# Two-layer hybrid-attention transformer trunk with RMS norms and convolutional gated feed-forward

A Trainium2 kernel in Tile, and a series of changes to it. Each change is traced through the code, then its result is given.

The trunk keeps the residual stream in eight SBUF tiles `X` and its norm-scaled high and low parts in `XH` and `XL`, so each projection from them is formed on the tensor engine as three float32r matmuls per chunk into PSUM. layer0 runs four stick-breaking pairs and four compressed, gated softmax pairs, layer1 runs eight softmax pairs with a forget bias, and each layer is followed by `ffn`. `drive` interleaves the code of an attention generator with the projections for the next pair, while the scalar and vector engines evacuate PSUM, split results and compute exponentials. Pools `xp`, `cp` and `wp` live for the whole trunk, and `qp`, `ap` and `c0` or `c1` live for one layer. Semaphores are derived from the tile accesses, and slots within a tag are reused when the earlier tile's accessors are done.

## The inputs

The reference program's inputs, by name, type and shape:

~~~text
x: float32 [1, 512, 1024]
attn_norm: float32 [2, 1024]
ffn_norm: float32 [2, 1024]
ev_w_in: float32 [1, 1024, 2840]
ev_cmp_pos_k: float32 [1, 32, 64]
ev_cmp_pos_v: float32 [1, 32, 64]
ev_cmp_w_k: float32 [1, 2048, 64]
ev_cmp_w_v: float32 [1, 2048, 64]
ev_w_out: float32 [1, 1024, 1024]
od_w_in: float32 [1, 1024, 3088]
od_b_f: float32 [1, 16]
od_w_out: float32 [1, 1024, 1024]
ffn_w_in: float32 [2, 1024, 5632]
ffn_conv_w: float32 [2, 3, 2816]
ffn_conv_b: float32 [2, 2816]
ffn_w_out: float32 [2, 2816, 1024]
final_norm: float32 [1024]
~~~

## The kernel

This version passes the check below.

~~~python
import math
from contextlib import ExitStack
import numpy as np
import concourse.bass as bass
import concourse.tile as tile
from concourse import mybir
from concourse._compat import with_exitstack
F32 = mybir.dt.float32
F32R = mybir.dt.float32r
BF = mybir.dt.bfloat16
AF = mybir.ActivationFunctionType
ALU = mybir.AluOpType
AX = mybir.AxisListType
PSUM = bass.MemoryType.PSUM
P = 128
SEQ = 512
D = 1024
NK = D // P
NF = 22
NB = SEQ // P
NEG = -1.0e30
EPS = 1e-6
ECLAMP = float(2.0 ** 57)
POFF = {0: 0, 1: 512, 3: 896, 2: 1024}
EOFF = [0, 128, 384, 768]
G0 = [0, 256, 512]
L0V = [256, 256, 280]
L1V = [272, 256, 256, 256]
def drive(*gens):
    items = [[g, n, 0] for g, n in gens]
    while items:
        items.sort(key=lambda t: t[2] / t[1])
        it = items[0]
        try:
            next(it[0])
            it[2] += 1
        except StopIteration:
            items.remove(it)
def chain(*gs):
    for g in gs:
        yield from g
@with_exitstack
def trunk(ctx, tc, A):
    nc = tc.nc
    pe, act, dve, pool, sp = nc.tensor, nc.scalar, nc.vector, nc.gpsimd, nc.sync
    EP = ctx.enter_context
    cp = EP(tc.tile_pool(name="cp", bufs=1))
    xp = EP(tc.tile_pool(name="xp", bufs=1))
    wp = EP(tc.tile_pool(name="wp", bufs=2))
    pp = EP(tc.tile_pool(name="pp", bufs=2, space=PSUM))
    def mm(out, l, r, st, sp_):
        pe.matmul(out, l, r, start=st, stop=sp_)
    X = [xp.tile([P, SEQ], F32, name=f"x{c}") for c in range(NK)]
    XH = [xp.tile([P, SEQ], F32R, name=f"xh{c}") for c in range(NK)]
    XL = [xp.tile([P, SEQ], F32R, name=f"xl{c}") for c in range(NK)]
    ng = cp.tile([P, 5, NK], F32, name="ng")
    sp.dma_start(ng, A["ng"])
    for c in range(NK):
        sp.dma_start(X[c], A["x"][c])
    ident = cp.tile([P, P], F32, name="ident")
    identb = cp.tile([P, P], BF, name="identb")
    trib = cp.tile([P, P], BF, name="trib")
    mk = cp.tile([P, SEQ], F32, name="mk")
    ones = cp.tile([P, P], F32, name="ones")
    sp.dma_start(ident, A["ident"])
    sp.dma_start(mk, A["mk"])
    tri32 = wp.tile([P, P], F32, tag="tri32", bufs=1, name="tri32")
    sp.dma_start(tri32, A["tri"])
    sp.dma_start(ones, A["ones"])
    pool.tensor_copy(identb, ident)
    pool.tensor_copy(trib, tri32)
    conv = cp.tile([P, 2, NF, 4], F32, name="conv")
    sp.dma_start(conv, A["conv"])
    rstd = cp.tile([P, SEQ], F32, name="rstd")
    rtok = cp.tile([P, NB], F32, name="rtok")
    acc = cp.tile([P, SEQ], F32, name="acc")
    def weights(src, shape):
        w = wp.tile(shape, F32, tag="wraw", bufs=3, name="wraw")
        sp.dma_start(w, src)
        h = wp.tile(shape, F32R, tag="whi", bufs=2, name="whi")
        l = wp.tile(shape, F32R, tag="wlo", bufs=2, name="wlo")
        act.copy(h, w)
        dve.tensor_sub(l, w, h.bitcast(F32))
        return h, l
    def unit(src, use):
        h, l = weights(src, [P, NK, P])
        ps = pp.tile([P, SEQ], F32, tag="mm", bufs=3, name="mm")
        yield
        for k in range(NK):
            mm(ps, h[:, k], XH[k], k == 0, False)
            mm(ps, l[:, k], XH[k], False, False)
            mm(ps, h[:, k], XL[k], False, k == NK - 1)
            yield
        use(ps)
        yield
    def vgroup(srcs, n, use):
        ws = [weights(s, [P, NK // 2, n]) for s in srcs]
        yield
        for tb in range(NB):
            t = slice(tb * P, tb * P + P)
            ps = pp.tile([P, SEQ], F32, tag="mm", bufs=3, name="mm")
            for k in range(NK):
                h, l = ws[k // 4]
                o = ps[:, 0:n]
                mm(o, XH[k][:, t], h[:, k % 4], k == 0, False)
                mm(o, XH[k][:, t], l[:, k % 4], False, False)
                mm(o, XL[k][:, t], h[:, k % 4], False, k == NK - 1)
                if k % 4 == 3:
                    yield
            use(tb, ps)
            yield
    def feed(c, layer, final=False, hold=False):
        sq = wp.tile([P, SEQ], F32, tag="sq", bufs=2, name="sq")
        act.activation(sq, X[c], AF.Square)
        if c == 0:
            pool.tensor_copy(acc, sq)
        else:
            pool.tensor_add(acc, acc, sq)
        if not (final or hold):
            scale_x(c, layer)
    def scale_x(c, layer):
        g = ng[:, layer, c:c + 1]
        act.activation(XH[c], X[c], AF.Copy, scale=g)
        dve.scalar_tensor_tensor(XL[c], X[c], g, XH[c].bitcast(F32), op0=ALU.mult, op1=ALU.subtract)
    def feed_late(m, layer):
        feed(m, layer, hold=m >= NK - 2)
        if m == NK - 1:
            scale_x(NK - 2, layer)
            scale_x(NK - 1, layer)
    def inv_sqrt(r, ss, n):
        t = wp.tile([P, SEQ], F32, tag="sq", bufs=2, name="rs_t")
        u = wp.tile([P, SEQ], F32, tag="sq", bufs=2, name="rs_u")
        t, u = t[:, :n], u[:, :n]
        dve.tensor_scalar(t, ss, 1.0 / D, EPS, op0=ALU.mult, op1=ALU.add)
        act.activation(u, t, AF.Ln)
        act.activation(r, u, AF.Exp, scale=-0.5)
        dve.tensor_mul(u, r, r)
        dve.scalar_tensor_tensor(u, t, -0.5, u, op0=ALU.mult, op1=ALU.mult)
        dve.scalar_tensor_tensor(r, u, 1.5, r, op0=ALU.add, op1=ALU.mult)
    def norm_stats(tok):
        ps = pp.tile([P, SEQ], F32, tag="mm", bufs=3, name="mm")
        mm(ps, ones, acc, True, True)
        inv_sqrt(rstd, ps, SEQ)
        if tok:
            ps2 = pp.tile([P, SEQ], F32, tag="mm", bufs=3, name="mm")
            for tb in range(NB):
                mm(ps2[:, tb:tb + 1], acc[:, tb * P:tb * P + P], ones[:, 0:1], True, True)
            inv_sqrt(rtok, ps2[:, :NB], NB)
    for c in range(NK):
        feed(c, 0)
    def split_q(qp, qf, name, rows=(0, 64)):
        qh = qp.tile([P, SEQ], F32R, tag="st_h", bufs=1, name="st_h")
        ql = qp.tile([P, SEQ], F32R, tag="st_l", bufs=1, name="st_l")
        act.copy(qh, qf)
        dve.tensor_sub(ql, qf, qh.bitcast(F32))
        q = qp.tile([P, 2, SEQ], F32R, tag="q2", bufs=2, name=name)
        for hd in range(2):
            for d0, s in ((rows[hd], qh), (64 - rows[hd], ql)):
                sp.dma_start(q[d0:d0 + 64, hd].bitcast(F32), s[hd * 64:hd * 64 + 64].bitcast(F32))
        return q
    def split_k(qp, kf, tag, bufs):
        kh = qp.tile([P, SEQ], F32R, tag="st_h", bufs=1, name="st_h")
        kl = qp.tile([P, SEQ], F32R, tag=tag + "l", bufs=bufs, name=tag + "l")
        act.copy(kh, kf)
        dve.tensor_sub(kl, kf, kh.bitcast(F32))
        k2 = qp.tile([P, 2, SEQ], F32R, tag=tag, bufs=bufs, name=tag)
        for hd in range(2):
            for d0 in (0, 64):
                sp.dma_start(k2[d0:d0 + 64, hd].bitcast(F32), kh[hd * 64:hd * 64 + 64].bitcast(F32))
        return k2, kl
    def evac(qp, ps, scale):
        f = qp.tile([P, SEQ], F32, tag="qf", bufs=2, name="qf")
        if scale == 1.0:
            dve.tensor_mul(f, ps, rstd)
        else:
            dve.scalar_tensor_tensor(f, ps, scale, rstd, op0=ALU.mult, op1=ALU.mult)
        return f
    def put_v(vt, h0, nh, tb, ps, c0):
        src = ps[:, c0:c0 + nh * 64].rearrange("p (h d) -> p h d", d=64)
        r = rtok[:, tb:tb + 1]
        act.activation(vt[:, h0:h0 + nh, tb, 0:64], src, AF.Copy, scale=r)
        dve.scalar_tensor_tensor(vt[:, h0:h0 + nh, tb, 64:128], src, r,
                                 vt[:, h0:h0 + nh, tb, 0:64].bitcast(F32),
                                 op0=ALU.mult, op1=ALU.subtract)
    def scores(ps, i, q, hd, k2, kl, kd, more=None):
        w = P * (i + 1)
        t = slice(i * P, i * P + P)
        r0 = 64 * kd
        mm(ps[:, 0:w], q[:, hd, t], k2[:, kd, 0:w], True, False)
        mm(ps[:, 0:w], q[r0:r0 + 64, hd, t], kl[r0:r0 + 64, 0:w], False, more is None)
        if more is not None:
            more(ps, w, i)
    def pv(ap, e, vt, vh, o, first, last):
        ph = ap.tile([P, 1280], F32R, tag="ph", bufs=2, name="ph")
        pl = ap.tile([P, 1280], F32R, tag="pl", bufs=2, name="pl")
        for grp, (g0, g1) in (((0,), (0, 512)), ((1, 3), (512, 1024)), ((2,), (1024, 1280))):
            ps = pp.tile([P, SEQ], F32, tag="t", bufs=2, name="t")
            for j in grp:
                for i in range(j, NB):
                    o0 = POFF[j] - g0 + (i - j) * P
                    pe.transpose(ps[:, o0:o0 + P], e[:, EOFF[i] + j * P:EOFF[i] + j * P + P], ident)
            act.copy(ph[:, g0:g1], ps[:, 0:g1 - g0])
            dve.tensor_sub(pl[:, g0:g1], ps[:, 0:g1 - g0], ph[:, g0:g1].bitcast(F32))
            yield
        for n, j in enumerate((0, 1, 3, 2)):
            w = SEQ - j * P
            mm(o[:, j * P:SEQ], vt[:, vh, j], ph[:, POFF[j]:POFF[j] + w], first and n == 0, False)
            mm(o[:, j * P:SEQ], vt[:, vh, j], pl[:, POFF[j]:POFF[j] + w], False, last and n == 3)
            yield
    def out_head(ap, o, hd, of):
        a, b = (0, 64) if hd == 0 else (64, 0)
        tmp = wp.tile([P, SEQ], F32, tag="sq", bufs=2, name="otmp")
        act.copy(tmp[a:a + 64], o[b:b + 64])
        dve.tensor_add(of[a:a + 64], o[a:a + 64], tmp[a:a + 64])
    def out_pair(of, oh, ol, c):
        act.copy(oh[c], of)
        dve.tensor_sub(ol[c], of, oh[c].bitcast(F32))
    def softmax_head(ap, q, hd, k2, kl, vt, vh, o, first, last, kd, more=None, gate=None):
        e = ap.tile([P, 1280], F32, tag="e", bufs=2, name="e")
        nm = ap.tile([P, NB], F32, tag="nm", bufs=2, name="nm")
        dn = ap.tile([P, NB], F32, tag="dn", bufs=2, name="dn")
        for i in range(NB):
            w = P * (i + 1)
            ps = pp.tile([P, SEQ], F32, tag="s", bufs=2, name="s")
            scores(ps, i, q, hd, k2, kl, kd, more)
            ei = e[:, EOFF[i]:EOFF[i] + w]
            dve.tensor_tensor_reduce(ei, ps[:, 0:w], mk[:, 384 - P * i:512], scale=-1.0, scalar=3.0e38,
                                     op0=ALU.add, op1=ALU.min, accum_out=nm[:, i:i + 1])
            act.activation(ei, ei, AF.Exp, bias=nm[:, i:i + 1], scale=-1.0, accum_out=dn[:, i:i + 1])
            yield
        dve.reciprocal(dn, dn)
        if gate is not None:
            dve.tensor_mul(dn, dn, gate)
        for i in range(NB):
            ei = e[:, EOFF[i]:EOFF[i] + P * (i + 1)]
            pool.tensor_scalar(ei, ei, dn[:, i:i + 1], 1.0, op0=ALU.mult, op1=ALU.mult)
        yield
        yield from pv(ap, e, vt, vh, o, first, last)
    def sb_head(ap, q, hd, k2, kl, vt, vh, o):
        e = ap.tile([P, 1280], F32, tag="e", bufs=2, name="e")
        for i in range(NB):
            w = P * (i + 1)
            ps = pp.tile([P, SEQ], F32, tag="s", bufs=2, name="s")
            def more(ps, w, i):
                mm(ps[:, i * P:w], identb, trib, False, True)
            scores(ps, i, q, hd, k2, kl, hd, more=more)
            z = ps[:, 0:w]
            ei = e[:, EOFF[i]:EOFF[i] + w]
            lt = ap.tile([P, SEQ], F32, tag="lt", bufs=2, name="lt")
            l = lt[:, 0:w]
            act.activation(ei, z, AF.Exp)
            dve.tensor_scalar(ei, ei, ECLAMP, None, op0=ALU.min)
            act.activation(l, ei, AF.Ln, bias=1.0)
            dve.tensor_tensor(l, z, l, op=ALU.max)
            dve.tensor_tensor_scan(ei[:, ::-1], l[:, ::-1], l[:, ::-1], 0.0, op0=ALU.add, op1=ALU.bypass)
            dve.tensor_sub(ei, z, ei)
            act.activation(ei, ei, AF.Exp)
            yield
        yield
        yield from pv(ap, e, vt, vh, o, True, True)
    def proj_out(srcs, oh, ol, nl, use=None):
        n = len(oh)
        for m in range(NK):
            ps = pp.tile([P, SEQ], F32, tag="mm", bufs=3, name="mm")
            k = 0
            for (src, kn) in srcs(m):
                h, l = weights(src, [P, kn, P])
                for kk in range(kn):
                    mm(ps, h[:, kk], oh[k], k == 0, False)
                    mm(ps, l[:, kk], oh[k], False, False)
                    mm(ps, h[:, kk], ol[k], False, k == n - 1)
                    k += 1
                    yield
            dve.tensor_add(X[m], X[m], ps)
            if use is not None:
                use(m)
            yield
    def layer0():
        with ExitStack() as es:
            qp = es.enter_context(tc.tile_pool(name="qp0", bufs=2))
            ap = es.enter_context(tc.tile_pool(name="ap0", bufs=2))
            c0 = es.enter_context(tc.tile_pool(name="c0", bufs=1))
            rc = c0.tile([P, SEQ], F32, name="rc")
            rs = c0.tile([P, SEQ], F32, name="rs")
            sp.dma_start(rc, A["ropec"])
            sp.dma_start(rs, A["ropes"])
            OH = [c0.tile([P, SEQ], F32R, name=f"oh{c}") for c in range(NK - 2)] + XH[NK - 2:]
            OL = [c0.tile([P, SEQ], F32R, name=f"ol{c}") for c in range(NK - 2)] + XL[NK - 2:]
            gates = c0.tile([P, NB, 24], F32, name="gates")
            gate = c0.tile([P, 3, 8, NB], F32, name="gate")
            Q, K, VT = {}, {}, {}
            def rope(f):
                s = ap.tile([P, SEQ], F32, tag="lt", bufs=2, name="swp")
                pool.memset(s, 0.0)
                for b in (0, 64):
                    sp.dma_start(s[b:b + 8], f[b + 8:b + 16])
                    sp.dma_start(s[b + 8:b + 16], f[b:b + 8])
                u = ap.tile([P, SEQ], F32, tag="lt", bufs=2, name="rp")
                dve.tensor_mul(u, s, rs)
                dve.tensor_mul(f, f, rc)
                dve.tensor_add(f, f, u)
            def q_use(key, rp):
                def use(ps):
                    f = evac(qp, ps, 0.125)
                    if rp:
                        rope(f)
                    Q[key] = (split_q(qp, f, "q2", (64 * (key[1] // 2),) * 2 if rp else (0, 64)), f)
                return use
            def k_use(key, rp, tag, bufs):
                def use(ps):
                    f = evac(qp, ps, 1.0)
                    if rp:
                        rope(f)
                    K[key] = split_k(qp, f, tag, bufs)
                return use
            def v_use(key, nh):
                vt = ap.tile([P, nh, NB, P], F32R, tag="vt", bufs=2, name="vt")
                VT[key] = vt
                def use(tb, ps):
                    put_v(vt, 0, nh, tb, ps, 0)
                    if key == "n":
                        act.activation(gates[:, tb], ps[:, 256:280], AF.Exp, scale=nrt[:, tb:tb + 1])
                return use
            U = A["wu0"]
            def wv(g):
                a = A[f"wv0_{g}"]
                return [a[0], a[1]]
            def sb_pair(p):
                of = ap.tile([P, SEQ], F32, tag="of", bufs=1, name="of")
                for hd in range(2):
                    h = 2 * p + hd
                    o = pp.tile([P, SEQ], F32, tag="o", bufs=1, name="o")
                    yield from sb_head(ap, Q[p][0], hd, *K[p], VT[h // 4], h % 4, o)
                    out_head(ap, o, hd, of)
                    yield
                out_pair(of, OH, OL, p)
            nrt = c0.tile([P, NB], F32, name="nrt")
            gq = unit(U[0], q_use(0, False))
            next(gq)
            norm_stats(True)
            dve.tensor_scalar(nrt, rtok, -1.0, None, op0=ALU.mult)
            for _ in gq:
                pass
            drive((unit(U[4], k_use(0, False, "k2", 2)), 10))
            drive((vgroup(wv(0), 256, v_use(0, 4)), 13))
            T2 = {}
            def c_use(key):
                def use(ps):
                    f = evac(qp, ps, 1.0)
                    t2 = ap.tile([P, 2, SEQ], F32, tag="e", bufs=2, name="t2")
                    for g in range(2):
                        sp.dma_start(t2[0:64, g], f[g * 64:g * 64 + 64])
                        sp.dma_start(t2[64:128, g, 0:SEQ - 1], f[g * 64:g * 64 + 64, 1:SEQ])
                    pt = c0.tile([P, 16], F32, name="pos" + key)
                    sp.dma_start(pt, A["pos" + key])
                    wc = ap.tile([P, 16, 64], F32, tag="ph", bufs=2, name="wc")
                    sp.dma_start(wc, A["wc" + key])
                    gt = ap.tile([P, 16, 2, 31], F32, tag="pl", bufs=2, name="gt")
                    for g in range(2):
                        for half in range(2):
                            v = t2[:, g, half * 16:half * 16 + 496]
                            v = v.rearrange("p (c r two) -> p r c two", r=8, two=2)[:, :, :, 0]
                            b = pt[:, half * 8:half * 8 + 8].unsqueeze(2).to_broadcast([P, 8, 31])
                            dve.tensor_add(gt[:, half * 8:half * 8 + 8, g], v, b)
                    ps2 = pp.tile([P, SEQ], F32, tag="s", bufs=2, name="s")
                    for lp in range(16):
                        gg = gt[:, lp].rearrange("p g c -> p (g c)")
                        if key == "k":
                            mm(ps2[0:64, 0:62], wc[:, lp], gg, lp == 0, lp == 15)
                        else:
                            mm(ps2[0:62, 0:64], gg, wc[:, lp], lp == 0, lp == 15)
                    if key == "k":
                        kc = c0.tile([64, 2, 31], F32, name="kc")
                        dve.tensor_copy(kc.rearrange("p g c -> p (g c)"), ps2[0:64, 0:62])
                        ks = c0.tile([64, 62], F32, name="ks")
                        pool.memset(ks, 0.0)
                        kcf = kc.rearrange("p g c -> p (g c)")
                        sp.dma_start(ks[0:8], kcf[8:16])
                        sp.dma_start(ks[8:16], kcf[0:8])
                        tab = c0.tile([64, 2, 62], F32, name="ctab")
                        sp.dma_start(tab, A["ctab"])
                        dve.tensor_mul(kcf, kcf, tab[:, 0])
                        dve.tensor_mul(ks, ks, tab[:, 1])
                        dve.tensor_add(kcf, kcf, ks)
                        bd = c0.tile([P, 2, 2, 32], F32, name="bd")
                        pool.memset(bd, 0.0)
                        for g in range(2):
                            for hh in range(2):
                                sp.dma_start(bd[hh * 64:hh * 64 + 64, g, hh, 0:31], kc[:, g])
                        T2["bd"] = bd
                    else:
                        vc = c0.tile([64, 64], F32, name="vc")
                        dve.tensor_copy(vc[0:62], ps2[0:62, 0:64])
                        vz = c0.tile([64, 2, 2, P], F32, name="vz")
                        pool.memset(vz, 0.0)
                        for g in range(2):
                            for hh in range(2):
                                sp.dma_start(vz[hh * 32:hh * 32 + 31, g, hh, 0:64], vc[g * 31:g * 31 + 31])
                        T2["vz"] = vz
                return use
            def make_gates():
                g = gates.rearrange("p t c -> p (t c)")
                dve.tensor_scalar(g, g, 1.0, None, op0=ALU.add)
                dve.reciprocal(g, g)
                dve.tensor_copy(gate.rearrange("p b h t -> p t h b"),
                                gates.rearrange("p t (h b) -> p t h b", b=3))
            cm = c0.tile([P, NB, 32], F32, name="cm")
            cv = c0.tile([P, NB], F32, name="cv")
            sp.dma_start(cm, A["cmask"])
            sp.dma_start(cv, A["cvalid"])
            def cmp_pair(p):
                g = p // 2
                qf = Q["n", p][1]
                ps = pp.tile([P, SEQ], F32, tag="s", bufs=2, name="s")
                bd = T2["bd"][:, g].rearrange("p h c -> p (h c)")
                for i in range(NB):
                    mm(ps[:, i * 64:i * 64 + 64], qf[:, i * P:i * P + P], bd, True, True)
                s = ap.tile([P, NB, 2, 32], F32, tag="cs", bufs=1, name="cs")
                m = ap.tile([P, NB, 2], F32, tag="cmx", bufs=1, name="cmx")
                z = ps[:, 0:256].rearrange("p (t h c) -> p t h c", h=2, c=32)
                dve.tensor_tensor(s, z, cm.unsqueeze(2).to_broadcast([P, NB, 2, 32]), op=ALU.add)
                dve.tensor_reduce(m, s, axis=AX.X, op=ALU.max)
                dve.tensor_tensor(s, s, m.unsqueeze(3).to_broadcast([P, NB, 2, 32]), op=ALU.subtract)
                act.activation(s, s, AF.Exp)
                dve.tensor_reduce(m, s, axis=AX.X, op=ALU.add)
                dve.reciprocal(m, m)
                dve.tensor_mul(m, m, cv.unsqueeze(2).to_broadcast([P, NB, 2]))
                dve.tensor_mul(m, m, gate[:, 0, 2 * p:2 * p + 2].rearrange("p h t -> p t h"))
                dve.tensor_tensor(s, s, m.unsqueeze(3).to_broadcast([P, NB, 2, 32]), op=ALU.mult)
                yield
                pt = pp.tile([P, SEQ], F32, tag="t", bufs=2, name="t")
                for i in range(NB):
                    pe.transpose(pt[0:64, i * P:i * P + P], s[:, i].rearrange("p h c -> p (h c)"), ident)
                pc = ap.tile([64, SEQ], F32, tag="lt", bufs=2, name="pc")
                act.copy(pc, pt[0:64])
                T2["pc"] = pc
                yield
            def nsa_pair(p):
                yield from cmp_pair(p)
                pc = T2["pc"]
                g = p // 2
                of = ap.tile([P, SEQ], F32, tag="of", bufs=1, name="of")
                for hd in range(2):
                    h = 2 * p + hd
                    o = pp.tile([P, SEQ], F32, tag="o", bufs=1, name="o")
                    mm(o, T2["vz"][:, g, hd], pc, True, False)
                    for b, key in ((1, "s"), (2, "w")):
                        yield from nsa_branch(p, g, hd, h, b, key, o)
                    out_head(ap, o, hd, of)
                    yield
                out_pair(of, OH, OL, 4 + p)
            def nsa_branch(p, g, hd, h, b, key, o):
                k2, kl2 = K[key]
                yield from softmax_head(ap, Q["n", p][0], hd, k2, kl2, VT["n"], 2 * (b - 1) + g, o, False, b == 2,
                                        g, gate=gate[:, b, h])
            drive((sb_pair(0), 26), (chain(unit(U[1], q_use(1, False)), unit(U[5], k_use(1, False, "k2", 2))), 20))
            drive((sb_pair(1), 26), (chain(unit(U[2], q_use(2, False)), unit(U[6], k_use(2, False, "k2", 2)),
                                           vgroup(wv(1), 256, v_use(1, 4))), 33))
            drive((sb_pair(2), 26), (chain(unit(U[3], q_use(3, False)), unit(U[7], k_use(3, False, "k2", 2)),
                                           unit(U[12], c_use("k")), unit(U[13], c_use("v"))), 40))
            drive((sb_pair(3), 26), (chain(vgroup(wv(2), 280, v_use("n", 4)), unit(U[14], k_use("s", True, "k2", 2)),
                                           unit(U[15], k_use("w", True, "k2", 2)), unit(U[8], q_use(("n", 0), True))), 43))
            make_gates()
            for p in range(4):
                nxt = [(unit(U[9 + p], q_use(("n", p + 1), True)), 10)] if p < 3 else []
                drive((nsa_pair(p), 52), *nxt)
            drive((proj_out(lambda m: [(A["wo0"][m], NK)], OH, OL, 1, lambda m: feed_late(m, 1)), 80))
    layer0()
    def ffn(layer, nl, final):
        norm_stats(False)
        with ExitStack() as es:
            fp = es.enter_context(tc.tile_pool(name=f"fp{layer}", bufs=2))
            for half in range(2):
                GH, GL = [], []
                for c in range(11 * half, 11 * half + 11):
                    cw = conv[:, layer, c]
                    a = fp.tile([P, SEQ], F32, tag="a", bufs=2, name="a")
                    t = fp.tile([P, SEQ], F32, tag="tt", bufs=2, name="tt")
                    b = fp.tile([P, SEQ], F32, tag="b", bufs=2, name="b")
                    def use_a(ps):
                        dve.tensor_mul(a, ps, rstd)
                        act.activation(t, a, AF.Identity, bias=cw[:, 3:4], scale=cw[:, 2:3])
                        dve.scalar_tensor_tensor(t[:, 2:], a[:, :SEQ - 2], cw[:, 0:1], t[:, 2:], op0=ALU.mult, op1=ALU.add)
                        dve.scalar_tensor_tensor(t[:, 1:], a[:, :SEQ - 1], cw[:, 1:2], t[:, 1:], op0=ALU.mult, op1=ALU.add)
                        act.activation(t, t, AF.Silu)
                    def use_b(ps):
                        dve.tensor_mul(b, ps, rstd)
                        dve.tensor_mul(b, b, t)
                        gh = fp.tile([P, SEQ], F32R, tag="gh", bufs=14, name="gh")
                        gl = fp.tile([P, SEQ], F32R, tag="gl", bufs=14, name="gl")
                        act.copy(gh, b)
                        dve.tensor_sub(gl, b, gh.bitcast(F32))
                        GH.append(gh)
                        GL.append(gl)
                    for _ in unit(A["wfi"][layer, 2 * c], use_a):
                        pass
                    for _ in unit(A["wfi"][layer, 2 * c + 1], use_b):
                        pass
                src = lambda m: [(A["wfo6"][layer, m, half], 6), (A["wfo5"][layer, m, half], 5)]
                use = (lambda m: feed(m, nl, final)) if half else None
                drive((proj_out(src, GH, GL, nl, use), 1))
    ffn(0, 2, False)
    def layer1():
        with ExitStack() as es:
            qp = es.enter_context(tc.tile_pool(name="qp1", bufs=2))
            ap = es.enter_context(tc.tile_pool(name="ap1", bufs=2))
            c1 = es.enter_context(tc.tile_pool(name="c1", bufs=1))
            OH = [c1.tile([P, SEQ], F32R, name=f"oh{c}") for c in range(NK - 2)] + XH[NK - 2:]
            OL = [c1.tile([P, SEQ], F32R, name=f"ol{c}") for c in range(NK - 2)] + XL[NK - 2:]
            bf = c1.tile([P, 16], F32, name="bf")
            sp.dma_start(bf, A["bf"])
            sel32 = c1.tile([P, 16], F32, name="sel32")
            sp.dma_start(sel32, A["sel"])
            sel = c1.tile([P, 16, P], F32R, name="sel")
            pool.tensor_copy(sel, sel32.unsqueeze(2).to_broadcast([P, 16, P]))
            lf = c1.tile([P, NB, P], F32, name="lf")
            pool.memset(lf, 0.0)
            ch = c1.tile([P, SEQ], F32R, name="ch")
            uo = c1.tile([P, SEQ], F32, name="uo")
            sp.dma_start(uo, A["uo"])
            Q, K, VT = {}, {}, {}
            U = A["wu1"]
            def q_use(key):
                def use(ps):
                    Q[key] = split_q(qp, evac(qp, ps, 0.125), "q2")
                return use
            def k_use(key):
                def use(ps):
                    K[key] = split_k(qp, evac(qp, ps, 1.0), "k2", 2)
                return use
            def v_use(g):
                vt = ap.tile([P, 4, NB, P], F32R, tag="vt", bufs=2, name="vt")
                VT[g] = vt
                def use(tb, ps):
                    if g == 0:
                        y = c1.tile([P, 16], F32, name="fy")
                        ab = c1.tile([P, 16], F32, name="fab")
                        dve.scalar_tensor_tensor(y, ps[:, 256:272], rtok[:, tb:tb + 1], bf, op0=ALU.mult, op1=ALU.add)
                        act.activation(ab, y, AF.Abs)
                        act.activation(ab, ab, AF.Exp, scale=-1.0)
                        act.activation(ab, ab, AF.Ln, bias=1.0)
                        dve.tensor_scalar(y, y, 0.0, None, op0=ALU.min)
                        dve.tensor_sub(lf[:, tb, 0:16], y, ab)
                        dve.tensor_copy(lf[:, tb, 32:48], lf[:, tb, 0:16])
                    put_v(vt, 0, 4, tb, ps, 0)
                return use
            def wv(g):
                a = A[f"wv1_{g}"]
                return [a[0], a[1]]
            def cums():
                ps = pp.tile([P, SEQ], F32, tag="s", bufs=2, name="s")
                for tb in range(NB):
                    mm(ps[:, tb * P:SEQ], lf[:, tb], uo[:, 0:SEQ - tb * P], tb == 0, tb == NB - 1)
                act.copy(ch, ps)
                dve.tensor_sub(ch[32:48], ps[32:48], ch[32:48].bitcast(F32))
            gq = unit(U[0], q_use(0))
            next(gq)
            norm_stats(True)
            for _ in gq:
                pass
            drive((unit(U[8], k_use(0)), 10))
            drive((vgroup(wv(0), 272, v_use(0)), 13))
            cums()
            def fox_pair(p):
                of = ap.tile([P, SEQ], F32, tag="of", bufs=1, name="of")
                for hd in range(2):
                    h = 2 * p + hd
                    o = pp.tile([P, SEQ], F32, tag="o", bufs=1, name="o")
                    def more(ps, w, i):
                        mm(ps[:, 0:w], sel[:, h], ch[:, 0:w], False, True)
                    yield from softmax_head(ap, Q[p], hd, *K[p], VT[h // 4], h % 4, o, True, True, hd, more=more)
                    out_head(ap, o, hd, of)
                    yield
                out_pair(of, OH, OL, p)
            for p in range(8):
                nxt = []
                if p < 7:
                    gs = [unit(U[p + 1], q_use(p + 1)), unit(U[9 + p], k_use(p + 1))]
                    n = 20
                    if p % 2 == 1:
                        gs.append(vgroup(wv(p // 2 + 1), 256, v_use(p // 2 + 1)))
                        n += 13
                    nxt = [(chain(*gs), n)]
                drive((fox_pair(p), 28), *nxt)
            drive((proj_out(lambda m: [(A["wo1"][m], NK)], OH, OL, 3, lambda m: feed_late(m, 3)), 80))
    layer1()
    ffn(1, 4, True)
    norm_stats(False)
    for c in range(NK):
        dve.scalar_tensor_tensor(X[c], X[c], ng[:, 4, c:c + 1], rstd, op0=ALU.mult, op1=ALU.mult)
        sp.dma_start(A["out"][c], X[c])
def _units(w):
    k, n = w.shape
    return np.ascontiguousarray(w.reshape(k // P, P, n // P, P).transpose(2, 1, 0, 3))
def _vg(w):
    n = w.shape[1]
    return np.ascontiguousarray(w.reshape(2, 4, P, n).transpose(0, 2, 1, 3))
def _consts():
    f = np.float32
    inv = (f(500000.0) ** (-(np.arange(8, dtype=f) * f(2.0) / f(16)))).astype(f)
    def rope(pos):
        ang = (pos.astype(f)[:, None] * inv[None, :]).astype(f)
        c, s = np.cos(ang).astype(f), np.sin(ang).astype(f)
        C = np.ones((64, len(pos)), f)
        S = np.zeros((64, len(pos)), f)
        C[0:8], C[8:16] = c.T, c.T
        S[0:8], S[8:16] = -s.T, s.T
        return C, S
    C, S = rope(np.arange(SEQ))
    c2, s2 = rope(np.arange(31) * 16 + 31)
    q = np.arange(P)
    tok = np.arange(SEQ).reshape(NB, P).T
    end = np.append(np.arange(31) * 16 + 31, 10 ** 6)
    cmask = np.where(end[None, None, :] <= tok[:, :, None], 0.0, NEG).astype(f)
    sel = np.zeros((P, 16), f)
    sel[np.arange(16), np.arange(16)] = -1.0
    sel[np.arange(16) + 32, np.arange(16)] = -1.0
    return dict(
        ident=np.eye(P, dtype=f),
        tri=np.where(q[None, :] < q[:, None], 0.0, NEG).astype(f),
        mk=np.concatenate([np.zeros((P, 384), f), np.where(q[None, :] <= q[:, None], 0.0, NEG).astype(f)], 1),
        uo=np.concatenate([(q[:, None] <= q[None, :]).astype(f), np.ones((P, 384), f)], 1),
        ones=np.ones((P, P), f),
        ropec=np.concatenate([C, C], 0), ropes=np.concatenate([S, S], 0),
        ctab=np.ascontiguousarray(np.stack([np.concatenate([c2, c2], 1), np.concatenate([s2, s2], 1)], 1)),
        cmask=cmask, cvalid=(tok >= 31).astype(f), sel=sel,
    )
def layout(inp):
    i = {k: np.asarray(v) for k, v in inp.items()}
    a = _consts()
    a["x"] = i["x"][0].T.reshape(NK, P, SEQ)
    norms = [i["attn_norm"][0], i["ffn_norm"][0], i["attn_norm"][1], i["ffn_norm"][1], i["final_norm"]]
    a["ng"] = np.stack(norms).reshape(5, NK, P).transpose(2, 0, 1)
    w = i["ev_w_in"][0]
    o = np.cumsum([0, 512, 512, 512, 512] + [128] * 6 + [24])
    sq, sk, sv, nq, kc, vc, ksl, vsl, kwn, vwn, g = [w[:, o[n]:o[n + 1]] for n in range(11)]
    a["wu0"] = _units(np.concatenate([sq, sk, nq, kc, vc, ksl, kwn], 1))
    a["wv0_0"], a["wv0_1"] = _vg(sv[:, :256]), _vg(sv[:, 256:])
    a["wv0_2"] = _vg(np.concatenate([vsl, vwn, g], 1))
    a["wo0"] = _units(i["ev_w_out"][0])
    for n, key in (("k", "ev_cmp_pos_k"), ("v", "ev_cmp_pos_v")):
        a["pos" + n] = i[key][0].reshape(16, P).T
        a["wc" + n] = i["ev_cmp_w_" + n][0].reshape(16, P, 64).transpose(1, 0, 2)
    w = i["od_w_in"][0]
    a["wu1"] = _units(w[:, :2048])
    v = w[:, 2048:3072]
    a["wv1_0"] = _vg(np.concatenate([v[:, :256], w[:, 3072:3088]], 1))
    for g in range(1, 4):
        a[f"wv1_{g}"] = _vg(v[:, g * 256:g * 256 + 256])
    a["bf"] = np.broadcast_to(i["od_b_f"][0][None, :], (P, 16))
    a["wo1"] = _units(i["od_w_out"][0])
    fi = i["ffn_w_in"].reshape(2, NK, P, 2, NF, P)
    a["wfi"] = fi.transpose(0, 4, 3, 2, 1, 5).reshape(2, 2 * NF, P, NK, P)
    fo = i["ffn_w_out"].reshape(2, 2, 11, P, NK, P).transpose(0, 4, 1, 3, 2, 5)
    a["wfo6"], a["wfo5"] = fo[:, :, :, :, :6], fo[:, :, :, :, 6:]
    cw = np.concatenate([i["ffn_conv_w"], i["ffn_conv_b"][:, None]], 1)
    a["conv"] = cw.reshape(2, 4, NF, P).transpose(3, 0, 2, 1)
    return {k: np.ascontiguousarray(v) for k, v in a.items()}
def kernel(**inputs):
    import concourse.bacc as bacc
    from concourse.bass_utils import run_bass_kernel_spmd
    arrays = layout(inputs)
    nc = bacc.Bacc("TRN2", target_bir_lowering=False, num_devices=1)
    A = {n: nc.dram_tensor(n, a.shape, mybir.dt.from_np(a.dtype), kind="ExternalInput").ap() for n, a in arrays.items()}
    A["out"] = nc.dram_tensor("out", (NK, P, SEQ), F32, kind="ExternalOutput").ap()
    with tile.TileContext(nc) as tc:
        trunk(tc, A)
    r = run_bass_kernel_spmd(nc, [arrays], core_ids=[0])
    return np.ascontiguousarray(r.results[0]["out"].reshape(D, SEQ).T)[None]
~~~

## The check

Each version is built for the chip and then run in the instruction-level simulator with its race detector on. The run must end, and the outputs must be finite and agree with the reference within bounds. A version can fail by a data race (a PSUM bank conflict among them), a semaphore race, a deadlock, NaN or inf, wrong values, a read of memory that it has not written, or a refusal by the build. The simulator fills memory that was never written with NaN and refuses most reads of bytes that still belong to an earlier tile. Tile gives a tile its slot at its first write; tiles of one tag take their slots in the order in which the code first writes them, while other ready work may be reordered; a deadlock over slots is found when the kernel is built.

## Change 1, to the kernel above

~~~diff
--- before.py
+++ after.py
@@ -284,18 +284,22 @@
             rs = c0.tile([P, SEQ], F32, name="rs")
             sp.dma_start(rc, A["ropec"])
             sp.dma_start(rs, A["ropes"])
-            OH = [c0.tile([P, SEQ], F32R, name=f"oh{c}") for c in range(NK - 2)] + XH[NK - 2:]
-            OL = [c0.tile([P, SEQ], F32R, name=f"ol{c}") for c in range(NK - 2)] + XL[NK - 2:]
+            swp = [c0.tile([P, SEQ], F32, name=f"swp{i}") for i in range(1)]
+            for s in swp:
+                pool.memset(s, 0.0)
+            nsw = [0]
+            OH = [c0.tile([P, SEQ], F32R, name=f"oh{c}") for c in range(NK)]
+            OL = [c0.tile([P, SEQ], F32R, name=f"ol{c}") for c in range(NK)]
             gates = c0.tile([P, NB, 24], F32, name="gates")
             gate = c0.tile([P, 3, 8, NB], F32, name="gate")
             Q, K, VT = {}, {}, {}
             def rope(f):
-                s = ap.tile([P, SEQ], F32, tag="lt", bufs=2, name="swp")
-                pool.memset(s, 0.0)
+                s = swp[nsw[0] % len(swp)]
+                nsw[0] += 1
                 for b in (0, 64):
                     sp.dma_start(s[b:b + 8], f[b + 8:b + 16])
                     sp.dma_start(s[b + 8:b + 16], f[b:b + 8])
-                u = ap.tile([P, SEQ], F32, tag="lt", bufs=2, name="rp")
+                u = qp.tile([P, SEQ], F32, tag="rp", bufs=1, name="rp")
                 dve.tensor_mul(u, s, rs)
                 dve.tensor_mul(f, f, rc)
                 dve.tensor_add(f, f, u)
~~~

This change gives layer0 private OH and OL tiles for all chunks, replaces the per-call zeroed swap tile of rope with one persistent swp tile zeroed once, and moves rp to its own slot in qp. Two things are to be checked: whether all tiles live together in layer0 fit in an SBUF partition, and whether each rope call finds swp holding only its own swapped rows and zeros.

When layer0 opens `c0`, five other SBUF pools are already open. Per partition, `xp` holds 24 tiles of 2048 bytes, 49152 in all. `cp` holds 8576. `wp` holds 35968, because the 280-column `vgroup` sets `wraw`, `whi` and `wlo` to 4480 bytes a slot. `qp0` had 28672 and gains 2048 for `rp`, which makes 30720. `ap0` holds 54432. The sum is 178848 bytes. The SBUF page of the Trainium skill gives 224 KiB less 16 KiB of descriptor scratch, about 212992 bytes, which leaves about 34100.

`c0` now asks for `rc`, `rs` and `swp0` (6144), sixteen `OH` and `OL` tiles (32768) and its smaller tiles (5312). That is 44224 bytes, about 10000 more than remain.

The swap tile is sound. Each rope call overwrites rows 0 to 15 and 64 to 79 over all 512 columns, no line writes its other rows after the memset, and tile accesses order each reuse. The build still stops at `c0`, which cannot be placed.

Verdict: the build refuses it.

Result: the version was refused by the build.

~~~text
ValueError: Not enough space for pool "c0" with 43.1875 kb per partition, max_allocated=0 in MemoryType.SB. There was 33.1875 kb per partition left
  Pool allocated at kernel.py:282
  line 671, in kernel: trunk(tc, A)
~~~

## Change 2, to the kernel above

~~~diff
--- before.py
+++ after.py
@@ -61,11 +61,13 @@
     identb = cp.tile([P, P], BF, name="identb")
     trib = cp.tile([P, P], BF, name="trib")
     mk = cp.tile([P, SEQ], F32, name="mk")
+    uo = cp.tile([P, SEQ], F32, name="uo")
     ones = cp.tile([P, P], F32, name="ones")
     sp.dma_start(ident, A["ident"])
     sp.dma_start(mk, A["mk"])
     tri32 = wp.tile([P, P], F32, tag="tri32", bufs=1, name="tri32")
     sp.dma_start(tri32, A["tri"])
+    sp.dma_start(uo, A["uo"])
     sp.dma_start(ones, A["ones"])
     pool.tensor_copy(identb, ident)
     pool.tensor_copy(trib, tri32)
@@ -109,27 +111,20 @@
                     yield
             use(tb, ps)
             yield
-    def feed(c, layer, final=False, hold=False):
+    def feed(c, layer, final=False):
         sq = wp.tile([P, SEQ], F32, tag="sq", bufs=2, name="sq")
         act.activation(sq, X[c], AF.Square)
         if c == 0:
             pool.tensor_copy(acc, sq)
         else:
             pool.tensor_add(acc, acc, sq)
-        if not (final or hold):
-            scale_x(c, layer)
-    def scale_x(c, layer):
-        g = ng[:, layer, c:c + 1]
-        act.activation(XH[c], X[c], AF.Copy, scale=g)
-        dve.scalar_tensor_tensor(XL[c], X[c], g, XH[c].bitcast(F32), op0=ALU.mult, op1=ALU.subtract)
-    def feed_late(m, layer):
-        feed(m, layer, hold=m >= NK - 2)
-        if m == NK - 1:
-            scale_x(NK - 2, layer)
-            scale_x(NK - 1, layer)
+        if not final:
+            g = ng[:, layer, c:c + 1]
+            act.activation(XH[c], X[c], AF.Copy, scale=g)
+            dve.scalar_tensor_tensor(XL[c], X[c], g, XH[c].bitcast(F32), op0=ALU.mult, op1=ALU.subtract)
     def inv_sqrt(r, ss, n):
-        t = wp.tile([P, SEQ], F32, tag="sq", bufs=2, name="rs_t")
-        u = wp.tile([P, SEQ], F32, tag="sq", bufs=2, name="rs_u")
+        t = wp.tile([P, SEQ], F32, tag="rs_t", bufs=1, name="rs_t")
+        u = wp.tile([P, SEQ], F32, tag="rs_u", bufs=1, name="rs_u")
         t, u = t[:, :n], u[:, :n]
         dve.tensor_scalar(t, ss, 1.0 / D, EPS, op0=ALU.mult, op1=ALU.add)
         act.activation(u, t, AF.Ln)
@@ -209,7 +204,7 @@
             yield
     def out_head(ap, o, hd, of):
         a, b = (0, 64) if hd == 0 else (64, 0)
-        tmp = wp.tile([P, SEQ], F32, tag="sq", bufs=2, name="otmp")
+        tmp = ap.tile([P, SEQ], F32, tag="otmp", bufs=1, name="otmp")
         act.copy(tmp[a:a + 64], o[b:b + 64])
         dve.tensor_add(of[a:a + 64], o[a:a + 64], tmp[a:a + 64])
     def out_pair(of, oh, ol, c):
@@ -295,7 +290,7 @@
                 for b in (0, 64):
                     sp.dma_start(s[b:b + 8], f[b + 8:b + 16])
                     sp.dma_start(s[b + 8:b + 16], f[b:b + 8])
-                u = ap.tile([P, SEQ], F32, tag="lt", bufs=2, name="rp")
+                u = qp.tile([P, SEQ], F32, tag="rp", bufs=1, name="rp")
                 dve.tensor_mul(u, s, rs)
                 dve.tensor_mul(f, f, rc)
                 dve.tensor_add(f, f, u)
@@ -431,7 +426,7 @@
                 pt = pp.tile([P, SEQ], F32, tag="t", bufs=2, name="t")
                 for i in range(NB):
                     pe.transpose(pt[0:64, i * P:i * P + P], s[:, i].rearrange("p h c -> p (h c)"), ident)
-                pc = ap.tile([64, SEQ], F32, tag="lt", bufs=2, name="pc")
+                pc = ap.tile([64, SEQ], F32, tag="pc", bufs=1, name="pc")
                 act.copy(pc, pt[0:64])
                 T2["pc"] = pc
                 yield
@@ -464,7 +459,7 @@
             for p in range(4):
                 nxt = [(unit(U[9 + p], q_use(("n", p + 1), True)), 10)] if p < 3 else []
                 drive((nsa_pair(p), 52), *nxt)
-            drive((proj_out(lambda m: [(A["wo0"][m], NK)], OH, OL, 1, lambda m: feed_late(m, 1)), 80))
+            drive((proj_out(lambda m: [(A["wo0"][m], NK)], OH, OL, 1, lambda m: feed(m, 1)), 80))
     layer0()
     def ffn(layer, nl, final):
         norm_stats(False)
@@ -505,19 +500,17 @@
             qp = es.enter_context(tc.tile_pool(name="qp1", bufs=2))
             ap = es.enter_context(tc.tile_pool(name="ap1", bufs=2))
             c1 = es.enter_context(tc.tile_pool(name="c1", bufs=1))
-            OH = [c1.tile([P, SEQ], F32R, name=f"oh{c}") for c in range(NK - 2)] + XH[NK - 2:]
-            OL = [c1.tile([P, SEQ], F32R, name=f"ol{c}") for c in range(NK - 2)] + XL[NK - 2:]
+            OH = [c1.tile([P, SEQ], F32R, name=f"oh{c}") for c in range(NK)]
+            OL = [c1.tile([P, SEQ], F32R, name=f"ol{c}") for c in range(NK)]
             bf = c1.tile([P, 16], F32, name="bf")
             sp.dma_start(bf, A["bf"])
-            sel32 = c1.tile([P, 16], F32, name="sel32")
+            sel32 = c1.tile([48, 16], F32, name="sel32")
             sp.dma_start(sel32, A["sel"])
-            sel = c1.tile([P, 16, P], F32R, name="sel")
-            pool.tensor_copy(sel, sel32.unsqueeze(2).to_broadcast([P, 16, P]))
-            lf = c1.tile([P, NB, P], F32, name="lf")
+            sel = c1.tile([48, 16, P], F32R, name="sel")
+            pool.tensor_copy(sel, sel32.unsqueeze(2).to_broadcast([48, 16, P]))
+            lf = c1.tile([P, NB, 48], F32, name="lf")
             pool.memset(lf, 0.0)
-            ch = c1.tile([P, SEQ], F32R, name="ch")
-            uo = c1.tile([P, SEQ], F32, name="uo")
-            sp.dma_start(uo, A["uo"])
+            ch = c1.tile([48, SEQ], F32R, name="ch")
             Q, K, VT = {}, {}, {}
             U = A["wu1"]
             def q_use(key):
@@ -550,8 +543,8 @@
             def cums():
                 ps = pp.tile([P, SEQ], F32, tag="s", bufs=2, name="s")
                 for tb in range(NB):
-                    mm(ps[:, tb * P:SEQ], lf[:, tb], uo[:, 0:SEQ - tb * P], tb == 0, tb == NB - 1)
-                act.copy(ch, ps)
+                    mm(ps[0:48, tb * P:SEQ], lf[:, tb], uo[:, 0:SEQ - tb * P], tb == 0, tb == NB - 1)
+                act.copy(ch, ps[0:48])
                 dve.tensor_sub(ch[32:48], ps[32:48], ch[32:48].bitcast(F32))
             gq = unit(U[0], q_use(0))
             next(gq)
@@ -582,7 +575,7 @@
                         n += 13
                     nxt = [(chain(*gs), n)]
                 drive((fox_pair(p), 28), *nxt)
-            drive((proj_out(lambda m: [(A["wo1"][m], NK)], OH, OL, 3, lambda m: feed_late(m, 3)), 80))
+            drive((proj_out(lambda m: [(A["wo1"][m], NK)], OH, OL, 3, lambda m: feed(m, 3)), 80))
     layer1()
     ffn(1, 4, True)
     norm_stats(False)
@@ -612,7 +605,7 @@
     tok = np.arange(SEQ).reshape(NB, P).T
     end = np.append(np.arange(31) * 16 + 31, 10 ** 6)
     cmask = np.where(end[None, None, :] <= tok[:, :, None], 0.0, NEG).astype(f)
-    sel = np.zeros((P, 16), f)
+    sel = np.zeros((48, 16), f)
     sel[np.arange(16), np.arange(16)] = -1.0
     sel[np.arange(16) + 32, np.arange(16)] = -1.0
     return dict(
~~~

This change gives layer1's OH and OL, rs_t, rs_u, otmp, rp and pc their own storage, moves uo to cp, folds scale_x back into feed, and trims sel, lf and ch to 48 rows or columns. Two things are to be checked: whether feed rewrites no XH or XL that proj_out matmuls still have to read, and whether the tiles live in layer0 and in layer1 fit in SBUF.

The diff gives `OH` and `OL` private tiles in layer1 only. In layer0 the lists still end in `XH[NK - 2:]` and `XL[NK - 2:]`, so `OH[6]` is `XH[6]`. `proj_out` there now calls `feed(m, 1)` after every m. At m = 6 `feed` rewrites `XH[6]` and `XL[6]` from `X[6]`, and at m = 7 the matmuls for k = 6 read those tiles as attention output. `X[7]` would be wrong. That fault needs a run, and the build comes before it.

Per partition, when layer0 opens `c0`, `xp` holds 49152 bytes, `cp` 10624 with `uo`, `wp` 40064 with `rs_t` and `rs_u`, `qp0` 30720 with `rp`, and `ap0` 58528 with `otmp` and `pc`. The sum is 189088. The SBUF page of the Trainium skill leaves about 212992 usable, so about 23900 remain, and `c0` needs 33984. It is about 10000 bytes short.

layer1 would need 223872 bytes in all, but layer0 opens first, and the build stops at its `c0`.

Verdict: the build refuses it.

Result: the version was refused by the build.

~~~text
ValueError: Not enough space for pool "c0" with 33.1875 kb per partition, max_allocated=0 in MemoryType.SB. There was 23.1875 kb per partition left
  Pool allocated at kernel.py:277
  line 660, in kernel: trunk(tc, A)
~~~

## Change 3, to the kernel above

~~~diff
--- before.py
+++ after.py
@@ -20,7 +20,6 @@
 NB = SEQ // P
 NEG = -1.0e30
 EPS = 1e-6
-ECLAMP = float(2.0 ** 57)
 POFF = {0: 0, 1: 512, 3: 896, 2: 1024}
 EOFF = [0, 128, 384, 768]
 G0 = [0, 256, 512]
@@ -50,6 +49,13 @@
     pp = EP(tc.tile_pool(name="pp", bufs=2, space=PSUM))
     def mm(out, l, r, st, sp_):
         pe.matmul(out, l, r, start=st, stop=sp_)
+    def table(last=None):
+        if last is None:
+            return act.preload_act_table_set("natural_log_exp_and_others").ins
+        with tc.issue_after(last):
+            return act.preload_act_table_set("natural_log_exp_and_others").ins
+    table()
+    silu = []
     X = [xp.tile([P, SEQ], F32, name=f"x{c}") for c in range(NK)]
     XH = [xp.tile([P, SEQ], F32R, name=f"xh{c}") for c in range(NK)]
     XL = [xp.tile([P, SEQ], F32R, name=f"xl{c}") for c in range(NK)]
@@ -248,10 +254,10 @@
             ei = e[:, EOFF[i]:EOFF[i] + w]
             lt = ap.tile([P, SEQ], F32, tag="lt", bufs=2, name="lt")
             l = lt[:, 0:w]
-            act.activation(ei, z, AF.Exp)
-            dve.tensor_scalar(ei, ei, ECLAMP, None, op0=ALU.min)
-            act.activation(l, ei, AF.Ln, bias=1.0)
-            dve.tensor_tensor(l, z, l, op=ALU.max)
+            act.activation(l, z, AF.Abs)
+            act.activation(l, l, AF.Exp, scale=-1.0)
+            act.activation(l, l, AF.Ln, bias=1.0)
+            dve.scalar_tensor_tensor(l, z, 0.0, l, op0=ALU.max, op1=ALU.add)
             dve.tensor_tensor_scan(ei[:, ::-1], l[:, ::-1], l[:, ::-1], 0.0, op0=ALU.add, op1=ALU.bypass)
             dve.tensor_sub(ei, z, ei)
             act.activation(ei, ei, AF.Exp)
@@ -482,7 +488,7 @@
                         act.activation(t, a, AF.Identity, bias=cw[:, 3:4], scale=cw[:, 2:3])
                         dve.scalar_tensor_tensor(t[:, 2:], a[:, :SEQ - 2], cw[:, 0:1], t[:, 2:], op0=ALU.mult, op1=ALU.add)
                         dve.scalar_tensor_tensor(t[:, 1:], a[:, :SEQ - 1], cw[:, 1:2], t[:, 1:], op0=ALU.mult, op1=ALU.add)
-                        act.activation(t, t, AF.Silu)
+                        silu.append(act.activation(t, t, AF.Silu).ins)
                     def use_b(ps):
                         dve.tensor_mul(b, ps, rstd)
                         dve.tensor_mul(b, b, t)
@@ -496,6 +502,8 @@
                         pass
                     for _ in unit(A["wfi"][layer, 2 * c + 1], use_b):
                         pass
+                if half:
+                    table(silu[-1])
                 src = lambda m: [(A["wfo6"][layer, m, half], 6), (A["wfo5"][layer, m, half], 5)]
                 use = (lambda m: feed(m, nl, final)) if half else None
                 drive((proj_out(src, GH, GL, nl, use), 1))
~~~

This change preloads the natural_log_exp_and_others table set at the start and after the last Silu of each ffn, and computes the softplus of sb_head from Abs, Exp and Ln without ECLAMP. Two things are to be checked: whether every activation runs with a table set that holds its function, and whether the new l is finite and right for every z, masked scores included.

`sb_head` now runs Abs, Exp and Ln; `ffn` runs Identity and Silu. The activation page of the Trainium skill states that `natural_log_exp_and_others` holds exp and ln, that cheap functions such as abs sit in every set, and that the back end puts a load before every activation that needs one. Silu therefore gets its own load wherever a preload stands. Each half of `ffn` appends 11 entries, so `silu` holds 22 at the first `table(silu[-1])`, and `issue_after` puts that preload behind the last of them. The table set is right at every activation.

The four lines give `l` = max(z, 0) + ln(1 + exp(-|z|)), which is softplus. The first Exp sees only non-positive arguments, so its result is at most 1 and Ln's at most ln 2; without `ECLAMP` nothing overflows. A masked score is near -1e30: Exp gives 0, Ln gives 0, the maximum gives 0, and `l` is 0. The scan then writes all w columns of `ei`, so the 1280 columns of `e` are filled, and the closing Exp sends masked entries to 0.

Verdict: it passes the check.

Result: the version passed the check.

## Change 4, on top of change 3

~~~diff
--- before.py
+++ after.py
@@ -20,6 +20,7 @@
 NB = SEQ // P
 NEG = -1.0e30
 EPS = 1e-6
+ECLAMP = float(2.0 ** 57)
 POFF = {0: 0, 1: 512, 3: 896, 2: 1024}
 EOFF = [0, 128, 384, 768]
 G0 = [0, 256, 512]
@@ -488,7 +489,7 @@
                         act.activation(t, a, AF.Identity, bias=cw[:, 3:4], scale=cw[:, 2:3])
                         dve.scalar_tensor_tensor(t[:, 2:], a[:, :SEQ - 2], cw[:, 0:1], t[:, 2:], op0=ALU.mult, op1=ALU.add)
                         dve.scalar_tensor_tensor(t[:, 1:], a[:, :SEQ - 1], cw[:, 1:2], t[:, 1:], op0=ALU.mult, op1=ALU.add)
-                        silu.append(act.activation(t, t, AF.Silu).ins)
+                        act.activation(t, t, AF.Silu)
                     def use_b(ps):
                         dve.tensor_mul(b, ps, rstd)
                         dve.tensor_mul(b, b, t)
@@ -502,8 +503,6 @@
                         pass
                     for _ in unit(A["wfi"][layer, 2 * c + 1], use_b):
                         pass
-                if half:
-                    table(silu[-1])
                 src = lambda m: [(A["wfo6"][layer, m, half], 6), (A["wfo5"][layer, m, half], 5)]
                 use = (lambda m: feed(m, nl, final)) if half else None
                 drive((proj_out(src, GH, GL, nl, use), 1))
~~~

This change removes the table preload after the last Silu in ffn, stops collecting Silu instructions in silu, and restores the constant ECLAMP. Two things are to be checked: whether the Ln and Exp activations that follow Silu run with a table set that holds them, and whether no remaining code needs the contents of silu or an ordering that the removed preload supplied.

After the last Silu of `ffn(0, 2, False)` come the copies in `weights`, the Square in `feed`, and then Ln and Exp of `inv_sqrt` in layer1's `norm_stats(True)`. After `ffn(1, 4, True)` the closing `norm_stats(False)` runs Ln and Exp again. The activation page of the Trainium skill warns that a function absent from the active set gives wrong data without a fault, and states that a back-end pass puts a load before every activation that needs one. Such a load serves these Ln and Exp calls; the explicit preload fixed the set and the place of a load.

`silu = []` stays empty, and its one reader, `table(silu[-1])`, goes in the same diff, so no index is taken. The remaining `table()` passes None and never enters `issue_after`. No line reads `ECLAMP`. The preload touched no tile: `use_b` still waits for Silu through `t`, and `inv_sqrt` still waits for the matmul on `acc` through `ps`. Every ordering the data needs remains.

Verdict: it passes the check.

Result: the version passed the check.
